# A change to a kernel

A Trainium2 kernel in raw Bass. Each change is traced through the code before it is run; then its result is given, and at the end why.

## The inputs

From the reference program:

~~~python
D_MODEL = 1024
BATCH = 1
SEQ = 1024
DEPTH = 1
DEC_BATCH = 8
DEC_SEQ = 1
PAST_LEN = 8192
PAGE_SIZE = 128
D_POOL = D_MODEL // 2
D_MLSTM = D_MODEL - D_POOL
POOL_WINDOWS = (2, 4, 8, 16)
POOL_GROUPS = len(POOL_WINDOWS)
POOL_GC = D_POOL // POOL_GROUPS
POOL_BUF = max(POOL_WINDOWS) - 1
NH = 4
DH = D_MLSTM // NH
MLSTM_CHUNK = 64
D_FF = 4 * D_MODEL
IN_DIM = D_POOL + 4 * D_MLSTM + 2 * NH
ALPHA = (2.0 * DEPTH) ** 0.25
BETA = (8.0 * DEPTH) ** -0.25
LN_EPS = 1e-5
kernel_name = "hymba_pool_mlstm_deepnorm_step"
_drawn_inputs = setup_inputs
def setup_inputs(seed: int = 0) -> dict:
    key = jax.random.key(seed)
    ks = jax.random.split(key, 24)
    nrm = jax.random.normal
    f32 = jnp.float32
    x_prompt = nrm(ks[0], (BATCH, SEQ, D_MODEL), f32)
    x_sample = nrm(ks[1], (DEC_BATCH, DEC_SEQ, D_MODEL), f32)
    state_pool = nrm(ks[2], (DEPTH, DEC_BATCH, POOL_BUF, D_POOL), f32)
    state_C = 0.5 * nrm(ks[3], (DEPTH, DEC_BATCH, NH, DH, DH), f32)
    state_n = 0.5 * nrm(ks[4], (DEPTH, DEC_BATCH, NH, DH), f32)
    state_m = nrm(ks[5], (DEPTH, DEC_BATCH, NH), f32)
    w_in = nrm(ks[6], (DEPTH, D_MODEL, IN_DIM), f32) * D_MODEL ** -0.5
    i_bias = 0.1 * nrm(ks[7], (DEPTH, NH), f32)
    f_bias = jnp.broadcast_to(jnp.linspace(3.0, 6.0, NH, dtype=f32), (DEPTH, NH)) + 0.1 * nrm(ks[8], (DEPTH, NH), f32)
    b_gate = jnp.concatenate([i_bias, f_bias], axis=-1)
    w_pool = nrm(ks[9], (DEPTH, POOL_GROUPS, POOL_GC, POOL_GC), f32) * POOL_GC ** -0.5
    pool_scale = 1.0 + 0.02 * nrm(ks[10], (DEPTH, D_POOL), f32)
    w_out = nrm(ks[11], (DEPTH, D_MODEL, D_MODEL), f32) * (D_MODEL ** -0.5) * BETA
    ln1_g = 1.0 + 0.02 * nrm(ks[12], (DEPTH, D_MODEL), f32)
    ln1_b = 0.02 * nrm(ks[13], (DEPTH, D_MODEL), f32)
    w_ff1 = nrm(ks[14], (DEPTH, D_MODEL, D_FF), f32) * D_MODEL ** -0.5
    b_ff1 = 0.02 * nrm(ks[15], (DEPTH, D_FF), f32)
    w_ff2 = nrm(ks[16], (DEPTH, D_FF, D_MODEL), f32) * (D_FF ** -0.5) * BETA
    b_ff2 = 0.02 * nrm(ks[17], (DEPTH, D_MODEL), f32)
    ln2_g = 1.0 + 0.02 * nrm(ks[18], (DEPTH, D_MODEL), f32)
    ln2_b = 0.02 * nrm(ks[19], (DEPTH, D_MODEL), f32)
    return {"x_prompt": x_prompt, "x_sample": x_sample,
            "state_pool": state_pool, "state_C": state_C, "state_n": state_n, "state_m": state_m,
            "w_in": w_in, "b_gate": b_gate, "w_pool": w_pool, "pool_scale": pool_scale,
            "w_out": w_out, "ln1_g": ln1_g, "ln1_b": ln1_b, "w_ff1": w_ff1, "b_ff1": b_ff1,
            "w_ff2": w_ff2, "b_ff2": b_ff2, "ln2_g": ln2_g, "ln2_b": ln2_b}
def setup_inputs(seed=0):
    import zlib
    import numpy as np
    out = dict(_drawn_inputs(seed))
    spreads = {}
    factors = {'pool_scale': 21.752,
     'ln1_g': 2.777,
     'b_ff1': 4.704,
     'b_ff2': 18.593,
     'ln2_g': 8.333,
     'ln2_b': 8.223,
     'ln1_b': 6.832}
    for name, (base, spread) in spreads.items():
        noise = np.random.default_rng([zlib.crc32(name.encode()), seed]).standard_normal(out[name].shape)
        drawn = base * np.exp(spread * noise) if base else spread * noise
        out[name] = jnp.asarray(drawn.astype(out[name].dtype))
    for name, factor in factors.items():
        out[name] = (out[name] * factor).astype(out[name].dtype)
    return out
~~~

## The kernel

This version passes the check below. Parts that the changes do not touch are left out, as marked.

~~~python
from contextlib import ExitStack
import concourse.bass as bass
from concourse import mybir
F32, F32R = mybir.dt.float32, mybir.dt.float32r
ACT = mybir.ActivationFunctionType
ALU = mybir.AluOpType
AX = mybir.AxisListType
P = 128
SEQ, NS = 1024, 8
D = 1024
KC = D // P
NT = SEQ + NS
NBLK = 3
BLK = NT // NBLK
NH, DH = 4, 128
# ... lines 16 to 31 left out
PROJ = [("A", 0), ("B", 0), ("A", 1), ("B", 1), ("A", 2), ("B", 2), ("A", 3), ("B", 3), ("U", 1), ("U", 0)]
U_OUT = 1 + len(PROJ)
# ... lines 34 to 39 left out
def build_layer(nc, a):
    ctx = ExitStack()
    with ctx:
        base = (nc.sbuf_base + 63) // 64 * 64
        R = {}
        def at(name, shape, off, dt=F32):
            size = 4
            for s in shape[1:]:
                size *= s
            R[name] = off + size
            return nc.alloc_sbuf_tensor_at(name, shape, dt, offset=base + off)
        XROW = NT * 4
        o_xh, o_xl, o_r1 = 0, KC * XROW, 2 * KC * XROW
        o_r2 = 3 * KC * XROW
        o_raw = 4 * KC * XROW
# ... lines 55 to 59 left out
        Y = at("y_acc", [P, KC, NT], o_r1)
        RAW = at("w_raw", [P, 2, KC * UW], o_raw)
# ... lines 62 to 68 stand in the diff
        o_fa = o_raw + 2 * SLOT
        SR = [at(f"s_raw{q}", [P, KC, UW], o_raw + SLOT * q) for q in range(2)]
# ... lines 71 to 79 left out
        Z = at("z_acc", [P, 4, 4, HALF], o_r2)
# ... lines 81 to 83 left out
        SPN = at("state_pool_nat", [P, 4 * P], o_r2 + 3 * XROW + 16384)
        CN = at("const_nat", [P, P], o_r2 + 3 * XROW + 16384 + 2048)
        SPT = at("state_pool_T", [P, 4, NS, NBUF], o_r2 + 4096)
# ... lines 87 to 91 left out
        def put(name, shape, dt=F32):
            t = at(name, shape, cur[0], dt)
            cur[0] = (R[name] + 31) // 32 * 32
            return t
        ONES = put("ones", [P, P])
        BC = put("bc_cols", [P, 4, NH, NS])
        COLS = put("gate_cols", [P, NCH, 4, NH])
        SM = put("sample_qkv", [P, 3, NH, NS])
        US = put("u_last", [P, 4, NBUF + NS])
        NO = put("n_out", [P, 36])
        WSUM = put("win_state", [P, 4, NS])
        INV = put("inv_count", [P, 16])
        o_lay = cur[0]
        E = put("decay", [P, 2, P])
        PT = put("probs", [P, 2, P])
        KW = put("k_weighted", [P, 2, P])
        QI = put("q_inter", [P, 2, P])
        HN = put("h_nat", [P, 2, P])
        VA = put("v_aug", [P, 2, DH + 1])
        CA = put("state_ring", [P, 3, DH + 1])
        WP = put("w_pool_sb", [P, 4, P])
        RBH = put("rows_hi", [P, NT], F32R)
        RBL = put("rows_lo", [P, NT], F32R)
# ... lines 115 to 120 stand in the diff
        CST = put("const_T", [P, 92])
# ... lines 122 to 129 stand in the diff
        TU = at("t_out", [P, 2, HALF], o_fa + 2 * XROW + 2 * HALF * 4)
        o_xn = o_fa + 2 * XROW + 4 * HALF * 4
        XN = at("x_nat", [P, 2, D], o_xn)
        RS = at("res_nat", [P, 2, D], o_xn + 8192)
        o_top = [o_r2, o_r2 + 2 * TOP, o_xn]
# ... lines 135 to 145 left out
        B_, S_, T_, D_, N_ = bank[3:8]
        def sem(name):
            return ctx.enter_context(nc.semaphore(name))
# ... lines 149 to 157 left out
        pool_step, smp_kept, wsum_ready = sem("pool_step"), sem("smp_kept"), sem("wsum_ready")
# ... lines 159 to 161 left out
        hn_ready, P_ready, kw_ready, qi_ready = sem("hn_ready"), sem("P_ready"), sem("kw_ready"), sem("qi_ready")
# ... lines 163 to 170 stand in the diff
        cat_hi, cat_lo, heads0_hi = sem("cat_hi"), sem("cat_lo"), sem("heads0_hi")
# ... lines 172 to 230 left out
        def quad(i, m=None):
            ms = slice(4 * (i // 2), 4 * (i // 2) + 4) if m is None else 4 * (i // 2) + m
            return Y[:, ms, HALF * (i % 2):HALF * (i % 2 + 1)]
# ... lines 234 to 236 left out
        for t in range(NOP * len(GROUPS)):
            for m in range(4):
                if t // NOP == 0 and t % NOP in Z_OF:
                    copy_no[t, m] = len(copy_no) + 1
                else:
# ... lines 242 to 247 stand in the diff
        w_out_v = a["w_out"][0].rearrange("(k p) n -> p k n", p=P)
        w1_v = a["w_ff1"][0].rearrange("(k p) n -> p k n", p=P)
        w2_v = a["w_ff2"][0].rearrange("(k p) n -> p k n", p=P)
        hs_v = nc.dram_tensor("h_first", (FG // P, P, NT), F32, kind="Internal").ap().rearrange("c p n -> p c n")
        ops_v = nc.dram_tensor("h_ops", (NOP, NSU, P, HALF), F32, kind="Internal").ap().rearrange("x u p n -> x p u n")
# ... lines 253 to 255 left out
        n0T = CST[:, 60:92].rearrange("p (b h) -> p h b", h=NH)
        pr, sa = slice(0, SEQ), slice(SEQ, NT)
# ... lines 258 to 262 left out
        def outputs_to(u):
            return N_GATE + 6 * u if u < U_OUT else N_PROJ + 2 * (u - U_OUT + 1)
# ... lines 265 to 285 left out
            return (gap % 3, gap // 3) if gap >= 0 else (None, None)
# ... lines 287 to 292 stand in the diff
        @block.sync
        def _(sp):
# ... lines 295 to 300 left out
            for u in range(1, U_OUT):
                kind, j = PROJ[u - 1]
# ... lines 303 to 305 left out
                if kind == "U":
                    sp.dma_start(slot, w_in_v[:, :, UW * j:UW * (j + 1)]).then_inc(raw_in[u % 2], 16)
                else:
                    for s in range(2):
                        c = 512 + 512 * s + DH * j + (1024 if kind == "B" else 0)
# ... lines 311 to 418 left out
        def norm1(pool, t):
# ... lines 420 to 422 left out
            nc.gpsimd.tensor_scalar(RS[0:n, q, :], RS[0:n, q, :], LNT[0:n, t % 3, 16:17], LNT[0:n, t % 3, 17:18],
                                    ALU.mult, ALU.add).then_inc(ln_norm, 1)
        @block.gpsimd
        def _(pool):
            G = nc.gpsimd
            G.memset(IDN[:, :], 0.0).then_inc(pool_step, 1)
# ... lines 429 to 431 left out
            G.memset(ONES[:, :], 1.0).then_inc(consts, 1)
            sel = TA[:, 0:2 * NH * P].rearrange("p (g h m) -> p g h m", g=2, h=NH)
            G.memset(sel, 0.0).then_inc(pool_step, 1)
# ... lines 435 to 438 left out
            G.tensor_copy(SEL[:, :, :, :], sel).then_inc(consts, 1)
            G.memset(VA[:, :, DH:DH + 1], 1.0).then_inc(consts, 1)
# ... lines 441 to 445 left out
            pool.dma_start(SPN[0:NS * NBUF, :], a["state_pool"][0].rearrange("b r c -> (b r) c")).then_inc(small_in, 16)
# ... lines 447 to 452 left out
            G.memset(RC[:, :], 0.0).then_inc(consts, 1)
            G.memset(TN[0:NH, :], 1.0).then_inc(pool_step, 1)
            pool.wait_ge(pool_step, 4)
            G.memset(TN[0:NH, pr].rearrange("h (c t) -> h c t", t=P)[:, :, 0:1], 0.0).then_inc(consts, 1)
            pool.dma_start(a["pool_s"][0, :, 0:NBUF - 1, :], a["state_pool"][0, :, 1:NBUF, :]).then_inc(outs, 16)
# ... lines 458 to 464 stand in the diff
                                pattern=[[0, 2], [1, P]], channel_multiplier=-1).then_inc(Em_ready, 1)
            def final_state(h):
                pool.wait_ge(C_ready, NCH * (h + 1))
                pool.dma_start(a["C_p"][0, 0, h, :, :], CA[:, NCH % 3, 0:DH]).then_inc(state_out, 16)
# ... lines 469 to 473 left out
            for h in range(NH):
# ... lines 475 to 479 left out
                    keep(h + 1, (2,))
# ... lines 481 to 489 stand in the diff
            pool.wait_ge(nat_read, 2)
# ... lines 491 to 499 stand in the diff
                    if x < len(TILES):
                        if x >= 2:
# ... lines 502 to 507 stand in the diff
                pool.dma_start(GB[:, i, :], a[name][0:1, :].to_broadcast([P, D])).then_inc(gb_in, 16)
            pool.wait_ge(gb_in, 32)
            for t, (t0, n) in enumerate(TILES[:8]):
                if t < 6:
                    pool.wait_ge(l2_norm, 2 * t + 2)
                    G.tensor_tensor(OUT[t % 3][0:n, :], OUT[t % 3][0:n, :], GB[0:n, 0, :], ALU.mult).then_inc(l2_pool, 1)
                    pool.wait_ge(l2_pool, t + 1)
                else:
# ... lines 516 to 522 stand in the diff
            A = nc.scalar.activation
            def split_hi(u):
# ... lines 525 to 534 left out
            A(SMALL[:, 3:4], ONES[:, 0:1], ACT.Copy)
# ... lines 536 to 549 left out
            A(CST[:, :], B_[:, 0:92], ACT.Copy).then_inc(stT_read, 1)
            act.wait_ge(stT_ready, 2)
            A(SPT[:, :, :, :].rearrange("p g b r -> p g (b r)"),
              S_[:, :].rearrange("p (g n) -> p g n", g=4)[:, :, 0:NS * NBUF], ACT.Copy).then_inc(stT_read, 1)
            def evac(u, i):
                kind, j = PROJ[u - 1]
# ... lines 556 to 559 left out
                if kind == "U":
                    A(Y[:, UCH[u, f], blk(b)], src, ACT.Copy).then_inc(gemm_read, 1)
                elif kind == "A":
                    if j >= 2 and i == 0:
                        act.wait_ge(smp_kept, 3 * (j - 1))
                    A(QKV[j % 2][:, f, blk(b)], src, ACT.Copy, scale=(DH ** -0.5 if f else 1.0)).then_inc(gemm_read, 1)
                elif f == 0:
                    A(QKV[j % 2][:, 2, blk(b)], src, ACT.Copy).then_inc(gemm_read, 1)
                else:
                    A(Y[:, 4 + j, blk(b)], src, ACT.Sigmoid).then_inc(gemm_read, 1)
# ... lines 570 to 589 left out
            def decay_and_v(p):
# ... lines 591 to 600 left out
                A(VA[:, :, 0:DH], T_[:, 256:512].rearrange("p (i n) -> p i n", i=2), ACT.Copy).then_inc(v_ready, 1)
# ... lines 602 to 621 left out
            def cat_hi_part(b, heads):
                ks = slice(4, 8) if heads else slice(0, 4)
                if heads and b == 1:
                    act.wait_ge(y_ready, NPAIR)
                if heads and b == NBLK - 1:
                    act.wait_ge(smp_y, 1)
                if not heads:
                    act.wait_ge(mixed_read, 10 + b)
                A(XH[:, ks, blk(b)], Y[:, ks, blk(b)], ACT.Copy).then_inc(cat_hi, 1)
            for i, g in enumerate((3, 2, 1, 0)):
                for b in range(NBLK):
                    act.wait_ge(mixed, 3 * i + b + 1)
                    A(Y[:, g, blk(b)], bank[b][:, 0:BLK], ACT.Copy, scale=CST[:, PS + g:PS + g + 1]).then_inc(mixed_read, 1)
# ... lines 635 to 641 left out
            def mix_evac(u, f):
# ... lines 643 to 645 left out
                if f == 0 and j == 0:
                    act.wait_ge(cat_lo, 2 * b + 2)
                A(Y[:, 2 * j + f, blk(b)], bank[n % 3][:, 0:BLK], ACT.Copy).then_inc(gemm_read, 1)
# ... lines 649 to 652 left out
            def x1_T(t):
                t0, n = TILES[t]
                act.wait_ge(nT_ready, t + 1)
                for f in range(KC):
                    A(Y[:, f, t0:t0 + n], (T_, D_)[f // 4][:, P * (f % 4):P * (f % 4) + n], ACT.Identity,
                      scale=CST[:, G1 + f:G1 + f + 1], bias=CST[:, B1 + f:B1 + f + 1]).then_inc(xv_ready, 1)
                act.wait_ge(xv_ready, KC * (t + 1))
                A(XH[:, :, t0:t0 + n], Y[:, :, t0:t0 + n], ACT.Copy).then_inc(x1_hi, 1)
            for u in range(U_OUT, U_FFN):
                b, j = (u - U_OUT) // 4, (u - U_OUT) % 4
                mix_evac(u, 0)
                if u == U_OUT:
# ... lines 665 to 671 stand in the diff
                    ln1_sqrt(3 * (b - 1) + j)
                mix_evac(u, 1)
                if u < U_FFN - 1:
                    split_hi(u + 2)
# ... lines 676 to 682 stand in the diff
                n, c, b = N_OUT + i, i % 4, i // 4
# ... lines 684 to 737 left out
            def w_hi_part(t):
# ... lines 739 to 745 left out
                elif t < 3:
# ... lines 747 to 759 left out
            def last_ln1(i):
# ... lines 761 to 766 stand in the diff
                last_ln1(i)
# ... lines 768 to 770 left out
                elif i == 8:
                    act.wait_ge(t_sum, 3)
                    A(TH[1][:, :, :], TS[1][:, :, :], ACT.Copy).then_inc(t_hi, 1)
                elif i == 9:
                    act.wait_ge(t_sum, 4)
                    A(TH[2][:, :, :], TS[2][:, :, :], ACT.Copy).then_inc(t_hi, 1)
                elif i == 10:
                    s_hi_12(at_unit(0, 0), 0)
                elif i == 11:
# ... lines 780 to 834 left out
        def _(dve):
            V = nc.vector
            stt = V.scalar_tensor_tensor
# ... lines 838 to 873 left out
            for g, w in enumerate(WINDOWS):
                V.tensor_reduce(WSUM[:, g, :], SPT[:, g, :, NBUF - (w - 1):NBUF], AX.X, ALU.add).then_inc(wsum_ready, 1)
# ... lines 876 to 907 left out
            for i, (g, src) in enumerate(((1, last_of_chunk), (1, of_samples), (2, of_samples), (3, of_samples))):
                onehot = IDN[:, 32 * g:32 * g + NH].rearrange("p (h o) -> p h o", o=1).to_broadcast([P, NH, NS])
                ins = V.tensor_tensor(ST[:, i, :, :], src.to_broadcast([P, NH, NS]), onehot, ALU.mult)
            row(ins, ROW_RX)
            def gate_columns():
# ... lines 913 to 918 left out
                V.tensor_copy(BC[:, :, :, :].rearrange("p k h b -> p (k h b)"), N_[:, 0:P]).then_inc(colT_read, 1)
            def gate_h(p):
                h, j, cs = pair(p)
                dve.wait_ge(s_ready, p + 2)
                V.tensor_tensor(Y[:, 4 + h, cs], S_[:, 256:512], Y[:, 4 + h, cs], ALU.mult).then_inc(y_ready, 1)
            def att1(p):
# ... lines 925 to 928 left out
                V.tensor_tensor(QI[:, :, :].rearrange("p i n -> p (i n)"), QKV[h % 2][:, 0, cs], B_[:, 256:512],
                                ALU.mult).then_inc(qi_ready, 1)
                dve.wait_ge(v_ready, p + 1)
                V.tensor_tensor(KW[:, :, :], T_[:, 0:256].rearrange("p (i n) -> p i n", i=2),
                                COLS[:, 2 * j:2 * j + 2, 2, h:h + 1].to_broadcast([P, 2, P]), ALU.mult).then_inc(kw_ready, 1)
                dve.wait_ge(s_ready, p + 1)
                dve.wait_ge(Em_ready, p + 1)
                V.tensor_tensor(PT[:, :, :].rearrange("p i n -> p (i n)"), S_[:, 0:256],
                                E[:, :, :].rearrange("p i n -> p (i n)"), ALU.mult).then_inc(P_ready, 1)
                if p:
                    gate_h(p - 1)
            def att2(p):
                h, j, _ = pair(p)
                dve.wait_ge(dC_ready, p + 1)
                for i in range(2):
# ... lines 944 to 947 left out
                    else:
# ... lines 949 to 951 left out
                        stt(new, old, BC[:, 0, h, c:c + 1], d, ALU.mult, ALU.add).then_inc(C_ready, 1)
            def att3(p):
                h, j, _ = pair(p)
                dve.wait_ge(num_ready, p + 1)
                den = N_[:, 0:258].rearrange("p (i n) -> p i n", i=2)[:, :, DH]
                V.tensor_tensor(SMALL[:, 32:34], den, COLS[:, 2 * j:2 * j + 2, 3, h], ALU.max).then_inc(den_ready, 1)
                dve.wait_ge(den_ready, 2 * p + 1)
                stt(SMALL[:, 34:36], den, -1.0, SMALL[:, 32:34], ALU.mult, ALU.max).then_inc(den_ready, 1)
# ... lines 960 to 967 stand in the diff
                if j == PAIRS - 1:
                    dve.wait_ge(C_ready, NCH * (h + 1))
                    V.tensor_copy(NO[:, 32 + h:33 + h], CA[:, NCH % 3, DH:DH + 1]).then_inc(ncol_ready, 1)
# ... lines 971 to 975 left out
            def window(g, n_out):
                w = WINDOWS[g]
                u = Y[:, g, :]
# ... lines 979 to 981 left out
                V.tensor_tensor(ST[:, 9, 0, :], WSUM[:, g, :], u[:, sa], ALU.add)
                win(V.tensor_tensor(TA[:, 9:8 + SEQ], u[:, 1:SEQ], u[:, 0:SEQ - 1], ALU.add))
                src, dst, d = TA, TB, 2
                while d < w:
                    win(V.tensor_tensor(dst[:, 8:8 + SEQ], src[:, 8:8 + SEQ], src[:, 8 - d:8 - d + SEQ], ALU.add))
                    src, dst, d = dst, src, 2 * d
                win(V.tensor_tensor(TAIL[:, 0:w - 1], src[:, 8:8 + w - 1], INV[:, 0:w - 1], ALU.mult))
                win(V.tensor_tensor(TAIL[:, 0:w - 1], TAIL[:, 0:w - 1], u[:, 0:w - 1], ALU.subtract))
                V.tensor_copy(u[:, 0:w - 1], TAIL[:, 0:w - 1])
                stt(u[:, w - 1:SEQ], src[:, 8 + w - 1:8 + SEQ], 1.0 / w, u[:, w - 1:SEQ], ALU.mult, ALU.subtract)
                stt(u[:, sa], ST[:, 9, 0, :], 1.0 / w, u[:, sa], ALU.mult, ALU.subtract).then_inc(pooled, 1)
            smp_c = [0]
            def step(ins):
# ... lines 995 to 1001 stand in the diff
                    split_lo(u + 1)
# ... lines 1003 to 1005 left out
                    dve.wait_ge(wsum_ready, 4)
# ... lines 1007 to 1014 stand in the diff
                    part, p = gap_pair(u, i)
# ... lines 1016 to 1019 left out
            gate_h(NPAIR - 1)
            def cat_lo_part(b, heads):
                ks = slice(4, 8) if heads else slice(0, 4)
                if heads and b == 0:
                    dve.wait_ge(y_ready, NPAIR)
# ... lines 1025 to 1064 stand in the diff
                V.bn_stats(L[:, 6:12], x1).then_inc(stats, 1)
                dve.wait_ge(stats, 3 * t + 1)
                V.bn_aggr(L[:, 12:14], L[:, 0:12]).then_inc(stats, 1)
                dve.wait_ge(stats, 3 * t + 2)
                V.tensor_scalar(L[:, 14:15], L[:, 13:14], EPS, None, ALU.add).then_inc(stats, 1)
            def scale_and_shift(t, sqrt_done, numbers):
# ... lines 1071 to 1074 left out
                stt(L[:, 17:18], L[:, 12:13], -1.0, L[:, 16:17], ALU.mult, ALU.mult).then_inc(numbers, 1)
            def ln1_a(t):
# ... lines 1077 to 1081 left out
                for half in range(2):
                    cs = slice(512 * half, 512 * (half + 1))
                    last = stt(RS[0:n, q, cs], XN[0:n, q, cs], ALPHA, (B_, S_)[half][0:n, :], ALU.mult, ALU.add)
# ... lines 1085 to 1088 left out
            def ln1_b(t):
                t0, n = TILES[t]
                dve.wait_ge(x1_hi, t + 1)
                V.tensor_tensor(XL[:, :, t0:t0 + n], Y[:, :, t0:t0 + n], XH[:, :, t0:t0 + n].bitcast(F32),
                                ALU.subtract).then_inc(x1_lo, 1)
            def ffn_lo(i):
                s = U_FFN + i
                q = (s + 1) % 2
                dve.wait_ge(hi_done, s + 1)
# ... lines 1098 to 1114 stand in the diff
                    if j >= 2 or b == 2 and j == 0:
                        ln1_b(t - 2 if j else t - 1)
                    if u < U_FFN - 1:
                        split_lo(u + 2)
# ... lines 1119 to 1125 stand in the diff
                S2, S1, S4 = (SS[r][:, x, :].rearrange("p (k n) -> p k n", n=P) for x in range(3))
                V.tensor_tensor(S1, w21, w22, ALU.add).then_inc(s_sum, 1)
# ... lines 1128 to 1151 left out
            def up_unit(j, r, last=False):
# ... lines 1153 to 1158 left out
                V.tensor_tensor(halves(HT[:, 0, 0:HALF]), halves(TMP[:, 0, :]), pair_sum(PC), ALU.add).then_inc(up_added, 1)
# ... lines 1160 to 1170 left out
                V.tensor_tensor(halves(HT[:, 1, HALF:NT]), halves(TMP[:, 0, :]), pair_sum(PA[r]), ALU.add).then_inc(up_added, 1)
# ... lines 1172 to 1178 left out
                V.tensor_tensor(halves(HT[:, 0, HALF:NT]), halves(TMP[:, 1, :]), pair_sum(PD), ALU.add).then_inc(up_added, 1)
# ... lines 1180 to 1196 left out
            def d_sums(g, x):
# ... lines 1198 to 1203 left out
                if x == 1:
# ... lines 1205 to 1208 left out
                    V.tensor_tensor(s1, a21, a22, ALU.add).then_inc(d_sum, 1)
# ... lines 1210 to 1238 left out
            def d_add(t, m):
# ... lines 1240 to 1255 left out
                if g == 0:
                    stt(y, y, ALPHA, pair_sum(PM[m]), ALU.mult, ALU.add).then_inc(dn_added, 1)
                else:
                    V.tensor_tensor(y, y, pair_sum(PM[m]), ALU.add).then_inc(dn_added, 1)
            def combine_first():
                dve.wait_ge(dn_added, add_no[NOP * 3 + 2, 3])
                y11 = quad(0)
                V.tensor_tensor(y11, y11, Z[:, 0, :, :], ALU.add).then_inc(combined, 1)
            def combine_t1():
                dve.wait_ge(dn_added, add_no[NOP * 3 + 3, 3])
                y12, y22 = quad(1), quad(3)
                V.tensor_tensor(y12, y12, Z[:, 1, :, :], ALU.add).then_inc(combined, 1)
                stt(y22, y22, ALPHA, Z[:, 1, :, :], ALU.mult, ALU.add).then_inc(combined, 1)
            def combine_t2():
                dve.wait_ge(dn_added, add_no[NOP * 3 + 4, 3])
                y12 = quad(1)
                V.tensor_tensor(Z[:, 2, :, :], Z[:, 2, :, :], Z[:, 0, :, :], ALU.add).then_inc(combined, 1)
                dve.wait_ge(combined, 4)
                V.tensor_tensor(y12, y12, Z[:, 2, :, :], ALU.add).then_inc(combined, 1)
            def combine_t3(x, m):
                if x == 0:
                    dve.wait_ge(dn_added, add_no[NOP * 3 + 5, 3])
                    V.tensor_tensor(Z[:, 3, :, :], Z[:, 3, :, :], Z[:, 2, :, :], ALU.add).then_inc(combined, 1)
                else:
# ... lines 1280 to 1282 left out
                    V.tensor_tensor(y, y, Z[:, 3, :, :], ALU.add).then_inc(combined, 1)
# ... lines 1284 to 1293 left out
            def add_down(m):
# ... lines 1295 to 1302 left out
                stt(y, z, CST[:, B2 + o:B2 + o + 1], y, ALU.add, ALU.add).then_inc(down_read, 1)
# ... lines 1304 to 1312 left out
            def ln2_gain(t):
                n = TILES[t][1]
                dve.wait_ge(l2_norm, 2 * t + 2)
                V.tensor_tensor(OUT[t % 3][0:n, :], OUT[t % 3][0:n, :], GB[0:n, 0, :], ALU.mult).then_inc(l2_g, 1)
# ... lines 1317 to 1408 left out
            V.tensor_tensor(OUT[2][0:n, :], OUT[2][0:n, :], GB[0:n, 1, :], ALU.add).then_inc(l2_last, 1)
        @block.tensor
        def _(pe):
            def mm(out, lhsT, rhs, start=True, stop=True):
                return nc.tensor.matmul(out, lhsT, rhs, start=start, stop=stop, skip_group_check=True)
            def tr(out, in_):
                n = in_.shape[0]
                return nc.tensor.transpose(out, in_, IDN[0:n, 0:n])
# ... lines 1417 to 1450 left out
            tr(B_[:, 0:92], CN[0:92, :]).then_inc(stT_ready, 1)
# ... lines 1452 to 1487 left out
            def att2(p):
# ... lines 1489 to 1491 left out
                for i in range(2):
                    last = mm(D_[:, 129 * i:129 * (i + 1)], KW[:, i, :], VA[:, i, :])
                last.then_inc(dC_ready, 1)
            def att3(p):
# ... lines 1496 to 1501 left out
                for i in range(2):
                    c = 2 * j + i
                    out = N_[:, 129 * i:129 * (i + 1)]
                    last = mm(out, PT[:, i, :], VA[:, i, :], True, c == 0)
                    if c:
                        last = mm(out, QI[:, i, :], CA[:, c % 3, :], False, True)
# ... lines 1508 to 1518 stand in the diff
                if u == 3:
                    pe.wait_ge(colT_read, 3)
                    pe.wait_ge(consts, 4)
                for i in range(6):
# ... lines 1523 to 1525 left out
                    if u == 2 and i == 1:
                        pe.wait_ge(dve_row, ROW_RX)
                        pe.wait_ge(stT_read, 2)
                        for x in range(2):
                            for c in range(4):
                                last = tr((T_, D_)[x][:, P * c:P * (c + 1)], RC[:, P * (4 * x + c):P * (4 * x + c + 1)])
                            last.then_inc(colT, 1)
                        mm(N_[:, 0:P], ONES[:, :], ST[:, 0:4, :, :].rearrange("p a h b -> p (a h b)")).then_inc(colT, 1)
# ... lines 1534 to 1536 left out
            for i, g in enumerate((3, 2, 1, 0)):
                pe.wait_ge(pooled, i + 1)
                for b in range(NBLK):
                    if i == 0:
                        pe.wait_ge(gemm_read, N_PROJ - 2 + b)
                    else:
                        pe.wait_ge(mixed_read, 3 * (i - 1) + b + 1)
# ... lines 1544 to 1562 stand in the diff
            def norm_T(t):
# ... lines 1564 to 1567 left out
                for f in range(KC):
                    last = tr((T_, D_)[f // 4][:, P * (f % 4):P * (f % 4) + n], RS[0:n, t % 2, P * f:P * (f + 1)])
                last.then_inc(nT_ready, 1)
            for u in range(U_OUT, U_FFN):
                b, j = (u - U_OUT) // 4, (u - U_OUT) % 4
# ... lines 1573 to 1579 stand in the diff
                        pe.wait_ge(mixed_read, 10 + n - N_PROJ)
                    unit_product(u, f, b, n, (4, 5, 6, 7, 0, 1, 2, 3),
                                 operands if j == f == 0 else None).then_inc(gemm_done, 1)
                    if b == 0:
                        if u == U_OUT and f == 0:
                            for g in range(4):
                                last = tr(B_[0:NBUF + NS, P * g:P * (g + 1)], US[:, g, :])
# ... lines 1587 to 1602 stand in the diff
                            norm_T(t - 1)
            mix_T(6)
# ... lines 1605 to 1614 left out
            def product(out, w_hi, w_lo, x_hi_, x_lo_, start, stop):
                for i in range(2):
                    o, ns = out[:, i, 0:HB], slice(HB * i, HB * (i + 1))
                    for k in range(4):
                        mm(o, w_hi(k), x_hi_[:, k, ns], start and k == 0, False)
# ... lines 1620 to 1742 left out
~~~

## The check

Each version is built for the chip and then run in the instruction-level simulator with its race detector on. The run must end, and the outputs must be finite and agree with the reference within bounds. A version can fail by a data race, a semaphore race, a deadlock, NaN or inf, wrong values, a read of memory that it has not written, or a refusal by the build. The simulator fills memory that was never written with NaN and refuses most reads of bytes that still belong to an earlier tile.

## Change 1, to the kernel above

~~~diff
--- before.py
+++ after.py
@@ -62,7 +62,8 @@
         WH = at("w_hi", [P, 2, KC * UW], o_wh, F32R)
         WL = at("w_lo", [P, 2, KC * UW], o_wl, F32R)
         QKV = [at("qkv0", [P, 3, NT], o_r2 + 3 * XROW), at("qkv1", [P, 3, NT], o_r2)]
-        C0 = at("sample_C", [P, NH, NS, DH], o_r2 + 3 * XROW)
+        C0 = at("sample_C", [P, 32, DH], o_r2 + 3 * XROW)
+        PROD = at("state_prod", [P, 16, DH], o_r2)
         TB = at("win_b", [P, 8 + NT], o_r2 + 3 * XROW + 16384)
         TOP = 4 * HALF * 4
         SLOT = 22528
@@ -115,6 +116,8 @@
         SEL = put("select", [P, 2, NH, P], F32R)
         TA = put("win_a", [P, 8 + NT])
         ST = put("sample_tmp", [P, 10, NH, NS])
+        ROWSEL = put("row_of_state", [P, NS, NH])
+        IW = put("state_decay", [P, 8])
         o_end = cur[0] - 256
         LNT = at("ln_stats", [P, 3, 20], o_end)
         IDN = put("identity", [P, P])
@@ -122,8 +125,10 @@
         SMALL = put("small", [P, 64])
         TAIL = SMALL[:, 49:64]
         assert base + cur[0] <= nc.sbuf_usable_end, (base + cur[0], nc.sbuf_usable_end)
-        VM = at("v_masked", [P, 2, 4, P], o_lay)
-        KVN = at("kv_sample_nat", [P, 2, P], o_lay + 4096)
+        SN = at("sample_rows_nat", [P, 3, P], o_lay)
+        QKS = at("state_qk", [P, 2, 32], o_lay + 1536)
+        VS = at("state_v", [P, P], o_lay + 2048)
+        RP = at("state_qC", [P, 2, P], o_lay + 2560)
         HC = at("h_blk", [P, 2, 4, BLK], o_fa + 4096)
         HT = at("h_unit", [P, 2, NT], o_fa)
         TMP = at("up_tmp", [P, 2, HALF], o_fa + 2 * XROW)
@@ -163,8 +168,9 @@
         C_ready, den_ready, r_ready, y_ready = sem("C_ready"), sem("den_ready"), sem("r_ready"), sem("y_ready")
         ncol_ready, state_out = sem("ncol_ready"), sem("state_out")
         c_in, prod_ready, smp_num = sem("c_in"), sem("prod_ready"), sem("smp_num")
+        sn_out, qk_in, vs_in, qC_ready = sem("sn_out"), sem("qk_in"), sem("vs_in"), sem("qC_ready")
         smp, smp_y, smp_n = sem("smp_step"), sem("smp_y"), sem("smp_n")
-        kvs_T, kvs_read, vm_ready, outer_ready = sem("kvs_T"), sem("kvs_read"), sem("vm_ready"), sem("outer_ready")
+        kvs_T, kvs_read = sem("kvs_T"), sem("kvs_read")
         C_new, c_out = sem("C_new"), sem("c_out")
         win_step, pooled, mixed, mixed_read = sem("win_step"), sem("pooled"), sem("mixed"), sem("mixed_read")
         nat_T, nat_read, nat_out, outs = sem("nat_T"), sem("nat_read"), sem("nat_out"), sem("outs")
@@ -242,6 +248,10 @@
                     add_no[t, m] = len(add_no) + 1
         def at_unit(j, r):
             return lambda k, c: j * (2 * k) + (k * r + c)
+        sn_d = nc.dram_tensor("sample_rows_d", (3, NS * NH, DH), F32, kind="Internal").ap()
+        state_v = lambda x, q: x[0].rearrange("b h d e -> (b h) d e")[:, 32 * q:32 * (q + 1), :]
+        def in_rows(plane):
+            return plane.rearrange("p x y -> p (x y)").rearrange("p (b h) -> p h b", h=NH)
         def blk(b):
             return slice(BLK * b, BLK * (b + 1))
         w_in_v = a["w_in"][0].rearrange("(k p) n -> p k n", p=P)
@@ -287,6 +297,7 @@
         UCH = {(9, 0): 3, (9, 1): 2, (10, 0): 1, (10, 1): 0}
         ROW_PAD, ROW_INV, ROW_M, ROW_NEGM, ROW_Z, ROW_A, ROW_W, ROW_LO, ROW_RX = 1, 2, 6, 7, 8, 9, 10, 11, 12
         NPAIR = NH * PAIRS
+        CAT_ORDER = ((1, True), (1, False), (2, False), (2, True))
         LN1_LAST = {1: ((0, 7),), 2: ((1, 6),), 3: ((0, 8),), 4: ((1, 7),), 6: ((1, 8),)}
         L2_BANK = (6, 0, 6, 0, 6, 0, 6, 0, 3)
         LN2_EARLY = {9: 0, 11: 1, 13: 2, 17: 3, 19: 4, 21: 5}
@@ -458,7 +469,8 @@
             def keep(h, js):
                 for j in js:
                     pool.wait_ge(gemm_read, N_GATE + 12 * h + 3 * j + 3)
-                    G.tensor_copy(SM[:, j, h, :], QKV[h % 2][:, j, sa]).then_inc(smp_kept, 1)
+                    G.tensor_copy(in_rows(SM[:, j, :, :])[:, h, :] if j == 1 else SM[:, j, h, :],
+                                  QKV[h % 2][:, j, sa]).then_inc(smp_kept, 1)
             def mask(p):
                 pool.wait_ge(E_ready, 2 * (p + 1))
                 G.affine_select(out=E[:, :, :], in_=E[:, :, :], compare_op=ALU.is_ge, fill=0.0, base=0,
@@ -481,9 +493,16 @@
                 final_state(h)
                 if h == NH - 2:
                     pool.wait_ge(num_ready, PAIRS * (NH - 1))
-                    for s in range(NH):
-                        pool.dma_start(C0[:, s, :, :], a["state_C"][0, :, s, :, :].rearrange("b d e -> d b e"))\
-                            .then_inc(c_in, 16)
+                    for q in range(4):
+                        pool.dma_start(C0[32 * q:32 * (q + 1), :, :], state_v(a["state_C"], q)).then_inc(c_in, 16)
+            pool.wait_ge(kvs_read, 1)
+            pool.dma_start(sn_d.rearrange("c r d -> r c d"), SN[0:32, :, :]).then_inc(sn_out, 16)
+            pool.wait_ge(sn_out, 16)
+            for q in range(4):
+                pool.dma_start(QKS[32 * q:32 * (q + 1), :, :],
+                               sn_d[0:2, :, 32 * q:32 * (q + 1)].rearrange("c r x -> r c x")).then_inc(qk_in, 16)
+            for q in range(4):
+                pool.dma_start(VS[32 * q:32 * (q + 1), :], sn_d[2]).then_inc(vs_in, 16)
             pool.wait_ge(nat_read, 1)
             pool.dma_start(a["pool_p"][0, 0, :, :], UN[0:NBUF, :]).then_inc(nat_out, 16)
             pool.dma_start(a["pool_s"][0, :, NBUF - 1, :], UN[NBUF:NBUF + NS, :]).then_inc(nat_out, 16)
@@ -491,9 +510,12 @@
             for h in range(NH):
                 pool.dma_start(a["n_s"][0, :, h, :], NN[NS * h:NS * (h + 1), :]).then_inc(nat_out, 16)
             pool.dma_start(a["n_p"][0, 0, :, :], NN[32:36, :]).then_inc(nat_out, 16)
-            for h in range(NH):
-                pool.wait_ge(C_new, NS * (h + 1))
-                pool.dma_start(a["C_s"][0, :, h, :, :].rearrange("b d e -> d b e"), C0[:, h, :, :]).then_inc(c_out, 16)
+            def store_C(x):
+                pool.wait_ge(C_new, x + 1)
+                for q in range(4):
+                    pool.dma_start(state_v(a["C_s"], q)[:, 16 * x:16 * (x + 1), :],
+                                   C0[32 * q:32 * (q + 1), 16 * x:16 * (x + 1), :]).then_inc(c_out, 16)
+            store_C(0)
             pool.wait_ge(nat_out, 16 * 7)
             for t in range(len(TILES)):
                 for x in ((0, 1) if t == 0 else (t + 1,)):
@@ -502,6 +524,8 @@
                             pool.wait_ge(res_done, x - 1)
                         token_dma(pool, XN[0:TILES[x][1], x % 2, :], a["x_prompt"], a["x_sample"], x, True, xn_in[x % 2])
                 norm1(pool, t)
+                if t == 2:
+                    store_C(1)
             pool.wait_ge(res_done, len(TILES))
             pool.wait_ge(dn_done, 4 * NOP * len(GROUPS))
             for i, name in enumerate(("ln2_g", "ln2_b")):
@@ -516,7 +540,7 @@
                     pool.wait_ge(l2_g, t - 5)
                 G.tensor_tensor(OUT[t % 3][0:n, :], OUT[t % 3][0:n, :], GB[0:n, 1, :], ALU.add).then_inc(l2_b, 1)
             pool.wait_ge(outs, 16 * 3)
-            pool.wait_ge(c_out, 16 * NH)
+            pool.wait_ge(c_out, 128)
             pool.wait_ge(state_out, 16 * NH)
         @block.scalar
         def _(act):
@@ -665,7 +689,7 @@
                     act.wait_ge(nat_T, 1)
                     A(UN[0:NBUF + NS, :], B_[0:NBUF + NS, :], ACT.Copy).then_inc(nat_read, 1)
                     act.wait_ge(kvs_T, 1)
-                    A(KVN[0:32, :, :], T_[0:32, 0:256].rearrange("p (i n) -> p i n", i=2), ACT.Copy).then_inc(kvs_read, 1)
+                    A(SN[0:32, :, :], T_[0:32, 0:384].rearrange("p (i n) -> p i n", i=3), ACT.Copy).then_inc(kvs_read, 1)
                     act.wait_ge(nat_T, 2)
                     A(NN[0:36, :], D_[0:36, 0:P], ACT.Copy).then_inc(nat_read, 1)
                 if b and j < 3:
@@ -676,7 +700,7 @@
                 else:
                     ffn_hi(1)
                 if b == 0:
-                    cat_hi_part(1 + j // 2, j % 2 == 0)
+                    cat_hi_part(*CAT_ORDER[j])
                 elif j >= 1:
                     x1_T(3 * (b - 1) + j - 1)
             def hidden(i):
@@ -761,6 +785,7 @@
                 for kind, t in LN1_LAST.get(i, ()):
                     (ln1_sqrt, x1_T)[kind](t)
             act.wait_ge(state_out, 16 * NH)
+            act.wait_ge(C_new, 2)
             ln1_sqrt(6)
             for i in range(12):
                 hidden(i)
@@ -960,8 +985,6 @@
                 dve.wait_ge(den_ready, 2 * p + 2)
                 if p:
                     dve.wait_ge(hn_ready, 2 * p)
-                if p >= NPAIR - NH:
-                    V.tensor_copy(ST[:, 7, p - (NPAIR - NH), :], N_[:, 264:264 + NS])
                 if p == NPAIR - NH:
                     V.tensor_copy(ST[:, 5:7, :, :].rearrange("p a h b -> p (a h b)"), N_[:, 300:364])
                 V.reciprocal(SMALL[:, 36:38], SMALL[:, 34:36]).then_inc(r_ready, 1)
@@ -995,7 +1018,7 @@
                 smp_c[0] += 1
                 ins.then_inc(smp, 1)
                 dve.wait_ge(smp, smp_c[0])
-            q_s, k_s, v_s = SM[:, 0, :, :], SM[:, 1, :, :], SM[:, 2, :, :]
+            q_s, k_s, v_s = SM[:, 0, :, :], in_rows(SM[:, 1, :, :]), SM[:, 2, :, :]
             iw_s, dw_s, em_s = BC[:, 1, :, :], BC[:, 2, :, :], BC[:, 3, :, :]
             for u in range(1, U_OUT):
                 if u > 1:
@@ -1007,8 +1030,14 @@
                 if u == 9:
                     dve.wait_ge(smp_kept, 3 * NH)
                     V.tensor_tensor(ST[:, 0, :, :], q_s, k_s, ALU.mult)
-                    step(V.tensor_tensor(ST[:, 2, :, :], q_s, iw_s, ALU.mult))
-                    V.tensor_tensor(ST[:, 1, :, :], n0T, ST[:, 2, :, :], ALU.mult).then_inc(prod_ready, 1)
+                    step(V.tensor_tensor(in_rows(ST[:, 2, :, :]), q_s, iw_s, ALU.mult))
+                    V.tensor_tensor(ST[:, 1, :, :], n0T, in_rows(ST[:, 2, :, :]), ALU.mult).then_inc(prod_ready, 1)
+                    V.tensor_tensor(in_rows(ST[:, 8, :, :]), v_s, dw_s, ALU.mult).then_inc(smp_n, 1)
+                    step(V.tensor_reduce(ROWSEL[:, :, :].rearrange("p b h -> p (b h)"),
+                                         IDN[:, :].rearrange("p (q r) -> p r q", q=4), AX.X, ALU.add))
+                    step(V.tensor_tensor(ST[:, 9, :, :].rearrange("p h b -> p (h b)").rearrange("p (b h) -> p b h", h=NH),
+                                         ROWSEL[:, :, :], iw_s.rearrange("p h b -> p b h"), ALU.mult))
+                    step(V.tensor_reduce(IW[:, 0:1], ST[:, 9:10, :, :].rearrange("p o h b -> p o (h b)"), AX.X, ALU.add))
                     V.memset(TA[:, 0:8], 0.0)
                     win(V.memset(TB[:, 0:8], 0.0))
                 for i in range(6):
@@ -1025,40 +1054,50 @@
                     V.tensor_copy(XH[:, ks, blk(b)], Y[:, ks, blk(b)]).then_inc(heads0_hi, 1)
                     dve.wait_ge(heads0_hi, 1)
                 else:
-                    dve.wait_ge(cat_hi, 2 * b + (0 if heads else 1))
+                    dve.wait_ge(cat_hi, 1 if b == 0 else 2 + CAT_ORDER.index((b, heads)))
                 V.tensor_tensor(XL[:, ks, blk(b)], Y[:, ks, blk(b)], XH[:, ks, blk(b)].bitcast(F32),
                                 ALU.subtract).then_inc(cat_lo, 1)
             s_, nq, num = ST[:, 5, :, :], ST[:, 6, :, :], ST[:, 7, :, :]
             step(V.tensor_tensor(s_, s_, dw_s, ALU.mult))
             V.tensor_tensor(ST[:, 3, :, :], s_, v_s, ALU.mult)
             step(V.tensor_tensor(nq, nq, s_, ALU.add))
-            V.tensor_tensor(num, num, ST[:, 3, :, :], ALU.add)
             step(V.tensor_tensor(ST[:, 4, :, :], nq, em_s, ALU.max))
             cat_lo_part(0, True)
             step(stt(nq, nq, -1.0, ST[:, 4, :, :], ALU.mult, ALU.max))
             step(V.reciprocal(ST[:, 4, :, :], nq))
-            step(V.tensor_tensor(num, num, ST[:, 4, :, :], ALU.mult))
-            V.tensor_tensor(Y[:, 4:8, sa], Y[:, 4:8, sa], num, ALU.mult).then_inc(smp_y, 1)
             V.tensor_tensor(ST[:, 0, :, :], k_s, dw_s, ALU.mult)
-            V.tensor_tensor(ST[:, 8, :, :], v_s, dw_s, ALU.mult).then_inc(smp_n, 1)
             NO_s = NO[:, 0:32].rearrange("p (h b) -> p h b", h=NH)
             step(V.tensor_tensor(NO_s, n0T, iw_s, ALU.mult))
             V.tensor_tensor(NO_s, NO_s, ST[:, 0, :, :], ALU.add).then_inc(smp_n, 1)
+            def state_planes(x):
+                return C0[:, 16 * x:16 * (x + 1), :]
+            def of_planes(c, x):
+                return QKS[:, c, 16 * x:16 * (x + 1)].rearrange("p (x o) -> p x o", o=1).to_broadcast([P, 16, DH])
+            def q_times_C(x):
+                dve.wait_ge(c_in, 64)
+                dve.wait_ge(qk_in, 64)
+                if x:
+                    dve.wait_ge(qC_ready, x)
+                step(V.tensor_tensor(PROD[:, :, :], state_planes(x), of_planes(0, x), ALU.mult))
+                for n in (8, 4, 2):
+                    step(V.tensor_tensor(PROD[:, 0:n, :], PROD[:, 0:n, :], PROD[:, n:2 * n, :], ALU.add))
+                V.tensor_tensor(RP[:, x, :], PROD[:, 0, :], PROD[:, 1, :], ALU.add).then_inc(qC_ready, 1)
+            def sample_heads():
+                dve.wait_ge(smp_num, 1)
+                step(V.tensor_tensor(num, N_[:, 0:32].rearrange("p (b h) -> p h b", h=NH), ST[:, 3, :, :], ALU.add))
+                step(V.tensor_tensor(num, num, ST[:, 4, :, :], ALU.mult))
+                V.tensor_tensor(Y[:, 4:8, sa], Y[:, 4:8, sa], num, ALU.mult).then_inc(smp_y, 1)
+            def new_C(x):
+                dve.wait_ge(vs_in, 64)
+                if x == 0:
+                    dve.wait_ge(qC_ready, 2)
+                else:
+                    dve.wait_ge(C_new, x)
+                step(V.tensor_tensor(PROD[:, :, :], VS[:, :].rearrange("p (o e) -> p o e", o=1).to_broadcast([P, 16, DH]),
+                                     of_planes(1, x), ALU.mult))
+                stt(state_planes(x), state_planes(x), IW[:, 0:1], PROD[:, :, :], ALU.mult, ALU.add).then_inc(C_new, 1)
             cat_lo_part(0, False)
             split_lo(U_OUT + 1)
-            def vmask(i):
-                dve.wait_ge(kvs_read, 1)
-                if i >= 2:
-                    dve.wait_ge(outer_ready, i - 1)
-                V.tensor_tensor(VM[0:32, i % 2, :, :], KVN[0:32, 1:2, :].to_broadcast([32, 4, P]),
-                                IDN[0:32, 4 * i:4 * i + 4].rearrange("p (a o) -> p a o", o=1).to_broadcast([32, 4, P]),
-                                ALU.mult).then_inc(vm_ready, 1)
-            def new_C(i):
-                dve.wait_ge(outer_ready, i + 1)
-                for x in range(4):
-                    h, s = (4 * i + x) // NS, (4 * i + x) % NS
-                    stt(C0[:, h, s, :], C0[:, h, s, :], BC[:, 1, h, s:s + 1], (B_, N_)[i % 2][:, P * x:P * (x + 1)],
-                        ALU.mult, ALU.add).then_inc(C_new, 1)
             def variance(x0, x1, t, stats):
                 L = LNT[0:TILES[t][1], t % 3, :]
                 V.bn_stats(L[:, 0:6], x0)
@@ -1098,17 +1137,20 @@
                 V.tensor_tensor(WL[:, q, :], RAW[:, q, :], WH[:, q, :].bitcast(F32), ALU.subtract).then_inc(lo_done, 1)
             for u in range(U_OUT, U_FFN):
                 b, j = (u - U_OUT) // 4, (u - U_OUT) % 4
-                if u == U_OUT:
-                    vmask(0)
                 if b == 0:
-                    vmask(2 * j + 1)
-                    new_C(2 * j)
                     split_lo(u + 2)
                     if j < 3:
-                        vmask(2 * j + 2)
-                    new_C(2 * j + 1)
-                    cat_lo_part(1 + j // 2, j % 2 == 0)
-                else:
+                        cat_lo_part(*CAT_ORDER[j])
+                    if j in (1, 2):
+                        q_times_C(j - 1)
+                    elif j == 3:
+                        new_C(0)
+                        sample_heads()
+                else:
+                    if b == 1 and j == 0:
+                        cat_lo_part(*CAT_ORDER[3])
+                    elif b == 1 and j == 3:
+                        new_C(1)
                     t = 3 * (b - 1) + j
                     if j < 3:
                         ln1_a(t)
@@ -1119,7 +1161,7 @@
                     else:
                         ffn_lo(1)
             dve.sem_inc(down_read, 3)
-            dve.wait_ge(c_out, 16 * NH)
+            dve.wait_ge(c_out, 128)
             def s_sums(n, r):
                 dve.wait_ge(s_in[r], n(8, 16) if r == 0 else n(8, 8))
                 w11, w12, w21, w22 = (SR[r][:, 4 * (x % 2):4 * (x % 2) + 4, P * (x // 2):P * (x // 2 + 1)] for x in range(4))
@@ -1508,11 +1550,8 @@
                 if p >= NPAIR - NH:
                     s = p - (NPAIR - NH)
                     if s == 0:
-                        pe.wait_ge(c_in, 16 * NH)
                         pe.wait_ge(prod_ready, 1)
-                        mm(N_[:, 300:364], ONES[:, :], ST[:, 0:2, :, :].rearrange("p a h b -> p (a h b)"))
-                    for b in range(NS):
-                        last = mm(N_[:, 264 + b:265 + b], C0[:, s, b, :], ST[:, 2, s, b:b + 1])
+                        last = mm(N_[:, 300:364], ONES[:, :], ST[:, 0:2, :, :].rearrange("p a h b -> p (a h b)"))
                 last.then_inc(num_ready, 1)
             for u in range(1, U_OUT):
                 pe.wait_ge(lo_done, u + 1)
@@ -1544,19 +1583,14 @@
                     mm(bank[b][:, 0:BLK], WP[:, g, :], Y[:, g, blk(b)]).then_inc(mixed, 1)
                 if i == 0:
                     att1(NPAIR)
-            def outer(i):
-                pe.wait_ge(vm_ready, i + 1)
-                if i >= 2:
-                    pe.wait_ge(C_new, 4 * (i - 1))
-                mm((B_, N_)[i % 2][:, :], KVN[0:32, 0, :],
-                   VM[0:32, i % 2, :, :].rearrange("p a n -> p (a n)")).then_inc(outer_ready, 1)
             def mix_T(t):
                 t0, n = TILES[t]
                 pe.wait_ge(gemm_read, N_PROJ + KC * (t // 3 + 1))
                 if t:
                     pe.wait_ge(res_done, t)
                 else:
-                    pe.wait_ge(C_new, 32)
+                    pe.wait_ge(nat_read, 2)
+                    pe.wait_ge(kvs_read, 1)
                 for f in range(KC):
                     last = tr((B_, S_)[f // 4][0:n, P * (f % 4):P * (f % 4 + 1)], Y[:, f, t0:t0 + n])
                 last.then_inc(mixT_ready, 1)
@@ -1573,7 +1607,7 @@
                 pe.wait_ge(lo_done, u + 1)
                 def operands(k, b=b):
                     if k in (0, 4):
-                        pe.wait_ge(cat_lo, 2 * b + (1 if k else 2))
+                        pe.wait_ge(cat_lo, 2 * b + (1 if k and b < 2 else 2))
                 for f in range(2):
                     n = N_PROJ + 2 * (u - U_OUT) + f
                     if n < N_PROJ + 3:
@@ -1587,16 +1621,17 @@
                             last.then_inc(nat_T, 1)
                             pe.wait_ge(smp_n, 2)
                             pe.wait_ge(ncol_ready, NH)
-                            tr(T_[0:32, 0:P], SM[:, 1, :, :].rearrange("p h b -> p (h b)"))
-                            tr(T_[0:32, P:2 * P], ST[:, 8, :, :].rearrange("p h b -> p (h b)")).then_inc(kvs_T, 1)
+                            for x, rows in enumerate((ST[:, 2, :, :], SM[:, 1, :, :], ST[:, 8, :, :])):
+                                last = tr(T_[0:32, P * x:P * (x + 1)], rows.rearrange("p x y -> p (x y)"))
+                            last.then_inc(kvs_T, 1)
                             tr(D_[0:36, 0:P], NO[:, :]).then_inc(nat_T, 1)
-                        else:
-                            pe.wait_ge(nat_read, 1)
-                            outer(2 * j + f - 1)
+                        elif j == 3 and f == 0:
+                            pe.wait_ge(qC_ready, 2)
+                            for x in range(2):
+                                last = mm(N_[:, 0:32], RP[:, x, :], ROWSEL[:, :, :].rearrange("p b h -> p (b h)"), x == 0, x == 1)
+                            last.then_inc(smp_num, 1)
                     else:
                         t = 3 * (b - 1) + j
-                        if b == 1 and j == f == 0:
-                            outer(7)
                         if f == 0 and j < 3:
                             mix_T(t)
                         elif f == 1 and j >= 1:
~~~

### Trace

1. Inventory, in diff order.
- Layout: `C0` becomes [P,32,DH], and `PROD` (8192 B) sits at `o_r2`.
- `ROWSEL` (8*4*4 = 128 B) and `IW` (32 B) are put after `ST` and before `o_end = cur[0] - 256`.
- `VM` and `KVN` go. `SN`, `QKS`, `VS`, `RP` come over `o_lay`.
- Semaphores: `sn_out`, `qk_in`, `vs_in`, `qC_ready` in; `vm_ready`, `outer_ready` out.
- Helpers `sn_d`, `state_v`, `in_rows`, `CAT_ORDER`.
- Pool: `keep` writes k in row order, C loads in four quarters, the DRAM bounce, `store_C`, the wait for 128.
- ACT: the `SN` copy, the `CAT_ORDER` order, `C_new` 2.
- DVE: the `N_[:, 264:]` copy goes; `ROWSEL`/`IW` are made at u == 9; `q_times_C`, `sample_heads`, `new_C` come in.
- PE: three transposes, the `N_[:, 0:32]` product, changed waits.

2. Is the new row layout consistent? `state_v` gives `C0[32q+r, x, e]` = C of row r = (b h), d = 32q+x. `QKS[32q+r, c, x]` comes from `sn_d[c, r, 32q+x]`, with c = 0 for q*iw and 1 for k. `VS[32q+r]` is row r of v*dw. The reduce over `IDN ... "p (q r) -> p r q"` sets `ROWSEL[p, r]` to 1 where p % 32 == r. Masking iw with it and summing gives `IW[p]` = iw of row p % 32. The product `RP` by `ROWSEL` sums the four d quarters per row into [e, (b h)]. The arithmetic agrees.

3. Do the overlays collide? `SN` takes o_lay 0..1536, `QKS` 1536..1792, `VS` 2048..2560, `RP` 2560..3584. They lie over `E`, `PT`, `KW`, `QI`. `SN` is written after `kvs_T`, which PE raises behind all its att3 matmuls, and the Trainium skill's TensorE page says matmuls complete in program order. PE's att3 follows DVE's read of `E`. The DMAs follow `kvs_read`; `RP` follows `qk_in`. These are free. `PROD` covers the start of `qkv1` (head 3) and `SPT`, both finished by then: `gate_h(NPAIR - 1)` stands before, and the state DMA chain follows the transposes. `C0` keeps its 16384 B and its wait for `num_ready` of head 2.

4. Do the concat counts agree? `cat_hi` is raised for (0,F)=1, (1,T)=2, (1,F)=3, (2,F)=4, (2,T)=5. DVE waits `2 + CAT_ORDER.index`, so 2, 3, 4, 5. `cat_lo` reaches 4 after block 1 and 6 after block 2. PE waits 3 then 4 for b = 1 and 6 for both halves of b = 2. ACT's `2 * b + 2` gives 4 and 6. All of them match.

5. Can unit j = 3 lock? PE at b = 0, j = 3, f = 0 waits `qC_ready` 2, raised by DVE at j = 1 and j = 2. These need `c_in` 64 and `qk_in` 64, both four DMAs of 16. PE then raises `smp_num`. DVE runs `new_C(0)` and `sample_heads`, raising `smp_y`, which ACT needs for (2, True) at the end of its unit. DVE's last `cat_lo_part` is at b = 1, j = 0, while PE first wants it at b = 2. Pool's `store_C(0)` waits `C_new` 1, raised at b = 0, j = 3, before the first token load, used at b = 1. `store_C(1)` follows `norm1(2)` and waits for `C_new` 2, from DVE at b = 1, j = 3, which needs only `vs_in` and `C_new` 1. No cycle appears.

6. PE writes `N_[:, 0:32]` with start and stop over x = 0, 1. Earlier DVE reads of `N_` precede `qC_ready` on DVE. Both operands are fp32 in SBUF and the output is 32 columns of one bank. `mix_T(0)` waits `nat_read` 2 and `kvs_read` 1 in place of `C_new` 32, covering ACT's reads of B_, T_ and D_.

7. What does `o_end` now cover? Before, the last put was `ST`, so `LNT` lay over the end of `ST[:, 8:10]`. Now the last put is `IW`. `IW` starts at cur - 32, since `TA` (4160 B), `ST` (1280 B), `ROWSEL` (128 B) and `IW` (32 B) are all multiples of 32 and the cursor is rounded to 32. `LNT` starts at cur - 256 with 240 B. So it covers 96 B of `ST[:, 9]`, the 128 B of `ROWSEL` (offsets 96..224) and the first 16 B of `IW` (224..240).

8. Which statistic falls on `IW[:, 0:1]`? It is at offset 224. Element (s, c) of `LNT` is at (20s + c)*4, so s = 2, c = 16 gives 56*4 = 224. `LNT[:, 2, 16]` is the multiplier `norm1` uses as `LNT[0:n, t % 3, 16:17]`, and `scale_and_shift` reads `L[:, 16:17]` as its factor. Token tile 2 therefore writes it over `IW[:, 0]`.

9. Is `ROWSEL` still wanted when that starts? Its last reader is the PE product at b = 0, j = 3. DVE waits `smp_num` in `sample_heads` before `ln1_a(0)` at b = 1. `ROWSEL` is dead by then, and so is `ST[:, 9]`.

10. Is `IW` dead? `new_C(0)` reads it at b = 0, j = 3, ahead of any statistics. `new_C(1)` runs at `b == 1 and j == 3`. DVE's order in block 1 is `ln1_a(0)`, `ln1_a(1)`, `ln1_a(2)` at j = 0, 1, 2, then `new_C(1)`. The tail of `ln1_a` is left out, yet column 16 of tile 2 must be written before then: PE's `norm_T(2)` at j = 3 needs `norm1(2)`, and the DVE lines printed for unit j = 3 contain no `scale_and_shift`. Moreover `store_C(1)` stands after `norm1(2)` on Pool. Were the write after `new_C(1)` after all, the value would survive, but no printed line in the loop offers such a place.

11. The consequence: `stt(state_planes(1), state_planes(1), IW[:, 0:1], PROD, ...)` scales planes 16..31 by 1/std of the tokens of tile 2, on the partitions that tile has, instead of by the decay iw of row p % 32. The state has spread 0.5 and the two factors are unrelated, so many d rows of many `C_s` entries are far off. Everything stays finite. Both accesses are on DVE, and the statistics chain waits on its own semaphores before it reads column 16, so no race need be raised.

12. Weighing: layouts, counts, overlays and bank use close. The alias of `LNT[:, 2, 16]` with `IW[:, 0]` is deterministic and corrupts `C_s` on every schedule. The forecast is finite wrong values in the new sample state. What doubt remains lies in the unseen tail of `ln1_a`.

Verdict before the run: it gives wrong values (chance of passing: 5 in 100).

### Result

The version read memory that it had not written, or went out of bounds.

~~~text
RuntimeError: Attempt to read data for sbuf tensor state_decay_127 (id: 84) accessed memory that's potentially conflicting with
  - ln_stats_128 (line 50, 
~~~

## Trying a fix

Steps 8, 10 and 11 found this: the message names `state_decay`, `IW`, as the tensor read and `ln_stats`, `LNT`, as the conflict. `IW` must survive until `new_C(1)`. The message is cut after `line 50, `, so any further conflicting tensor is not shown.

~~~diff
--- before.py
+++ after.py
@@ -118,7 +118,7 @@
         ST = put("sample_tmp", [P, 10, NH, NS])
         ROWSEL = put("row_of_state", [P, NS, NH])
-        IW = put("state_decay", [P, 8])
         o_end = cur[0] - 256
         LNT = at("ln_stats", [P, 3, 20], o_end)
+        IW = put("state_decay", [P, 8])
         IDN = put("identity", [P, P])
         CST = put("const_T", [P, 92])
~~~

`o_end` now follows `ROWSEL`. `LNT` covers the 128 bytes of `ST[:, 9]` and 112 bytes of `ROWSEL`, both dead before `ln1_a(0)`, and ends 16 bytes below `IW`. `IW` keeps its address and the space total stays the same. `o_end` falls by 32 bytes, yet remains above its place before the change. The remaining risk is a left-out overlay or a later fault that the stopped run hid; a pass is likely. Chance of passing: 86 in 100.

The patched version passed the check.

The patched version passed the check (it was not run on a chip). That bears out the fault at `IW`, which keeps its address while `LNT` now ends below it. The patch cures the fault, adds no waits and gives up no part of the change. `LNT` still covers 112 B of `ROWSEL`, which is safe because DVE waits for `smp_num`, behind PE's last read of `ROWSEL`, before `ln1_a(0)`. A `put` of its own for `LNT` would also do, if the space assertion allows it.

## Why change 1 failed

The rule is one live owner per byte, and it comes from the check's text: most reads of bytes through one name are refused once they belong to another tile. Before the change, `ST` was the last buffer before `o_end`, so the overlay fell on planes 8 and 9 of `ST` alone, and their last reads came before the block-1 statistics.

By the code's addresses a chip would be harmed too (not run): planes 16..31 of `C0` would be scaled by a token statistic instead of the decay, on the partitions that token tile 2 has.

The trace in hindsight. Steps 7 to 10 found the real alias, and their sums hold. The error is in steps 11 and 12, which follow the bad scale into `C_s` and forecast finite wrong values.

That assumed the read would be let through. The check refuses "most reads of bytes that still belong to an earlier tile", and `IW` and `LNT` are two separately named `at` allocations over the same bytes. By step 10 the statistic of tile 2 is written through `LNT` before `new_C(1)` reads `IW`, so the run stops at the read and no output is compared. The tail of `ln1_a` is left out, so the place of that write is inferred from the printed order. The check's own text, the two allocations and the order in step 10 were enough to forecast a refused read before the run.

Step 11 asked only whether a race would be raised, not whether the ownership check would be.

To carry over. When a buffer is added behind one whose tail is overlaid at a fixed distance from the cursor, recompute which bytes the overlay now covers and whether they are read after its first write. If they are, and the overlay wrote them last, this check refuses most such reads as conflicting, before wrong values can reach an output.
